# A change to a kernel

A Trainium2 kernel in Tile. Each change is traced through the code before it is run; then its result is given, and at the end why.

## The inputs

From the reference program:

~~~python
D_MODEL = 1024
BATCH = 1
SEQ = 512
DEPTH = 1
SSM_GROUP_CH = 16
SSM_WIDTH = D_MODEL // 2
SSM_GROUPS = SSM_WIDTH // SSM_GROUP_CH
SSM_STATE = 64
DT_MIN = 1e-3
DT_MAX = 1e-1
GMLP_WIDTH = D_MODEL // 2
GMLP_HEADS = 8
GMLP_HEAD_DIM = GMLP_WIDTH // GMLP_HEADS
CHUNK = 128
PROJ_WIDTH = SSM_WIDTH + 2 * GMLP_WIDTH + 2 * D_MODEL
N_EXPERTS = 32
TOP_K = 4
D_EXPERT = D_MODEL
SWIGLU_LIMIT = 7.0
SWIGLU_ALPHA = 1.702
ROUTE_BLOCK = 128
N_MOD = 6
EPS = 1e-6
kernel_name = 'hybrid_s5_gmlp_moe_block'
_first_inputs = setup_inputs
_narrow_inputs = setup_inputs
~~~

The reference program's inputs, by name, type and shape:

~~~text
x: float32 [1, 512, 1024]
c: float32 [1, 1024]
ada_w: float32 [1, 1024, 6144]
ada_b: float32 [1, 6144]
norm1_g: float32 [1, 1024]
w_in: float32 [1, 1024, 3584]
ssm_a_re: float32 [1, 32, 64]
ssm_a_im: float32 [1, 32, 64]
ssm_log_dt: float32 [1, 32]
ssm_b_re: float32 [1, 32, 64, 16]
ssm_b_im: float32 [1, 32, 64, 16]
ssm_c_re: float32 [1, 32, 16, 64]
ssm_c_im: float32 [1, 32, 16, 64]
ssm_d: float32 [1, 512]
ssm_glu_w: float32 [1, 512, 512]
ssm_glu_b: float32 [1, 512]
w_branch_a: float32 [1, 512, 1024]
gmlp_ln_g: float32 [1, 512]
gmlp_ln_b: float32 [1, 512]
gmlp_ws: float32 [1, 8, 128, 128]
gmlp_bs: float32 [1, 8, 128]
w_branch_b: float32 [1, 512, 1024]
w_out: float32 [1, 1024, 1024]
norm2_g: float32 [1, 1024]
router_w: float32 [1, 1024, 32]
router_b: float32 [1, 32]
moe_w_in: float32 [1, 32, 1024, 2048]
moe_b_in: float32 [1, 32, 2048]
moe_w_out: float32 [1, 32, 1024, 1024]
moe_b_out: float32 [1, 32, 1024]
final_g: float32 [1024]
~~~

## The kernel

This version passes the check below. Parts that the changes do not touch are left out, as marked.

~~~python
import math
from contextlib import ExitStack, nullcontext
import concourse.bass as bass
import concourse.tile as tile
from concourse import mybir
from concourse.bass import ds
from concourse._compat import with_exitstack
F32 = mybir.dt.float32
F32R = mybir.dt.float32r
BF16 = mybir.dt.bfloat16
I32 = mybir.dt.int32
U32 = mybir.dt.uint32
AF = mybir.ActivationFunctionType
OP = mybir.AluOpType
MAGIC = 12582912.0
TWO_PI_A = 6.28125
TWO_PI_B = 0.0019350051879882812
TWO_PI_C = 2.0 * math.pi - TWO_PI_A - TWO_PI_B
INV_TWO_PI = 1.0 / (2.0 * math.pi)
LN2_A = 0.693359375
LN2_B = math.log(2.0) - LN2_A
EPS = 1e-6
RSQRT_MAGIC = 1597463007.0
S, D = 512, 1024
NE, TOPK, DE = 32, 4, 1024
SLOT = 32
NBMAX = S // SLOT
LIMIT, ALPHA = 7.0, 1.702
def dap(src, offset, dims):
    return bass.AP(tensor=src.tensor, offset=src.offset + offset, ap=dims)
@with_exitstack
def tile_hybrid_block(ctx: ExitStack, tc: tile.TileContext, x, c, ada_w, ada_b, norm1_g, w_in,
# ... lines 33 to 37 left out
    v, sc, pe, gp = nc.vector, nc.scalar, nc.tensor, nc.gpsimd
    PS = bass.MemoryType.PSUM
    const = ctx.enter_context(tc.tile_pool(name="const", bufs=1))
    big = ctx.enter_context(tc.tile_pool(name="big", bufs=nh))
    dram = ctx.enter_context(tc.tile_pool(name="dram", bufs=1, space=bass.MemoryType.DRAM))
    front = ExitStack()
    sm = front.enter_context(tc.tile_pool(name="sm", bufs=1))
    sst = ExitStack()
    ssm = sst.enter_context(tc.tile_pool(name="ssm", bufs=1, side="right"))
    wst = ExitStack()
    wsp = wst.enter_context(tc.tile_pool(name="wsp", bufs=3))
    psg = front.enter_context(tc.tile_pool(name="psg", bufs=4, space=PS))
    psm = front.enter_context(tc.tile_pool(name="psm", bufs=4, space=PS))
    def H(shape, dt=F32, name="h"):
        return big.tile(shape, dt, tag="H", name=name)
    def G():
        return psg.tile([128, 512], F32, tag="g", name="g")
    def M():
        return psm.tile([128, 512], F32, tag="m", name="m")
    def dump(name, ap):
        if dbg is not None and name in dbg:
            gp.dma_start(dbg[name], ap)
    jp = sm.tile([128, 128], I32, name="jp")
    gp.iota(jp, pattern=[[1, 128]], base=0, channel_multiplier=-1)
    ident = const.tile([128, 128], F32, name="ident")
    v.tensor_scalar(ident, jp, 0.0, None, op0=OP.is_equal)
    halfpi = const.tile([128, 1], F32, name="halfpi")
    v.memset(halfpi, math.pi / 2)
    iota_c = sm.tile([128, 128], F32, name="iota_c")
    gp.iota(iota_c, pattern=[[1, 128]], base=0, channel_multiplier=0,
            allow_small_or_imprecise_dtypes=True)
    cR = sm.tile([8, 128], F32, name="cR")
    nc.sync.dma_start(cR, dap(c, 0, [[128, 8], [1, 128]]))
    def quarter_rows(src, offset, eng):
        t = wsp.tile([128, 256], F32, tag="rb", bufs=3, name="rb")
        for q in range(4):
            eng.dma_start(t[32 * q:32 * q + 32, :], dap(src, offset + 256 * q, [[0, 32], [1, 256]]))
        return t
    r_b1 = quarter_rows(ada_b, 1024, nc.scalar)
    r_b0 = quarter_rows(ada_b, 0, nc.scalar)
    r_g1 = quarter_rows(norm1_g, 0, nc.scalar)
    def ada_load(vec):
        t = []
        for kk in range(4):
            w = H([128, 2, 1024], name="adaw")
            nc.sync.dma_start(w, dap(ada_w, 2 * kk * 128 * 6144 + vec * 1024,
                                     [[6144, 128], [128 * 6144, 2], [1, 1024]]))
            t.append(w)
        return t
    xt = []
    for i in range(2):
# ... lines 89 to 102 left out
    def wload(src, width, k0, nk, col):
        w = H([128, nk, 512], name="wraw")
        nc.sync.dma_start(w, dap(src, k0 * 128 * width + col,
                                 [[width, 128], [128 * width, nk], [1, 512]]))
        return w
    def wloads(src, width, K, col):
        return [wload(src, width, k0, 4, col) for k0 in range(0, K, 4)]
    raw_in = [wloads(w_in, 3584, 8, 512 * g) for g in range(3)]
    rt = ssm.tile([128, 128], F32, name="rt")
    v.memset(rt, 0.0)
    sml = ssm.tile([128, 34], F32, name="sml")
# ... lines 114 to 123 left out
    def rsqrt_of(dst, ms, pool, n):
        t = pool.tile([128, n], F32, tag="rs_t", bufs=2, name="rs_t")
        u = pool.tile([128, n], F32, tag="rs_u", bufs=2, name="rs_u")
        v.tensor_scalar(t, ms, EPS, None, op0=OP.add)
        v.tensor_scalar(dst.bitcast(I32), t.bitcast(I32), -0.5, RSQRT_MAGIC, op0=OP.mult, op1=OP.add)
        for _ in range(3):
            v.tensor_mul(u, dst, dst)
            v.tensor_mul(u, u, t)
            v.tensor_scalar(u, u, -0.5, 1.5, op0=OP.mult, op1=OP.add)
            v.tensor_mul(dst, dst, u)
    ssq8, ssq = sm.tile([128, 2, 4], F32, name="ssq8"), sm.tile([128, 4], F32, name="ssq")
# ... lines 135 to 139 left out
    rstd1 = sm.tile([128, 4], F32, name="rstd1")
# ... lines 141 to 144 left out
    def split(dst_hi, dst_lo, src, lo=v):
        sc.activation(dst_hi, src, AF.Copy)
        lo.tensor_sub(dst_lo, src, dst_hi)
    def tt(shape, name):
        return ssm.tile([128] + list(shape), F32, name=name)
# ... lines 150 to 153 left out
    are, aim = cols[:, 0:16], cols[:, 16:32]
    keep = sm.tile([128, 12], F32, name="keep")
# ... lines 156 to 161 left out
    v.tensor_scalar(kk_, kk_, MAGIC, None, op0=OP.subtract)
    v.tensor_scalar(kk_, kk_, -1000.0, 1000.0, op0=OP.max, op1=OP.min)
    v.scalar_tensor_tensor(ff_, kk_, -LN2_A, ldt, op0=OP.mult, op1=OP.add)
    v.scalar_tensor_tensor(ff_, kk_, -LN2_B, ff_, op0=OP.mult, op1=OP.add)
    v.tensor_scalar(ff_, ff_, -1.0, 1.0, op0=OP.max, op1=OP.min)
    pw = tt([16], "pw")
    v.tensor_scalar(pw, ff_, 1.0 / 5040.0, None, op0=OP.mult)
    for n in (720.0, 120.0, 24.0, 6.0, 2.0, 1.0):
        v.scalar_tensor_tensor(pw, pw, 1.0 / n, ff_, op0=OP.add, op1=OP.mult)
    v.tensor_scalar(kk_, kk_, -127.0, 127.0, op0=OP.max, op1=OP.min)
    v.tensor_scalar(kk_, kk_, 127.0, 8388608.0, op0=OP.add, op1=OP.mult)
    ki = ssm.tile([128, 16], I32, name="ki")
# ... lines 174 to 179 left out
    def reduce_angle(dst, src, kt):
        v.tensor_scalar(kt, src, INV_TWO_PI, MAGIC, op0=OP.mult, op1=OP.add)
        v.tensor_scalar(kt, kt, MAGIC, None, op0=OP.subtract)
        v.scalar_tensor_tensor(dst, kt, -TWO_PI_A, src, op0=OP.mult, op1=OP.add)
        v.scalar_tensor_tensor(dst, kt, -TWO_PI_B, dst, op0=OP.mult, op1=OP.add)
        v.scalar_tensor_tensor(dst, kt, -TWO_PI_C, dst, op0=OP.mult, op1=OP.add)
        v.tensor_scalar(dst, dst, -math.pi, math.pi, op0=OP.max, op1=OP.min)
    r1 = tt([16], "r1")
    reduce_angle(r1, th, t1)
    em, ta = tt([16], "em"), tt([16], "ta")
    v.tensor_scalar(ta, aa, -100.0, 100.0, op0=OP.max, op1=OP.min)
    v.tensor_scalar(ta, ta, 1.0 / 64.0, None, op0=OP.mult)
    v.tensor_scalar(em, ta, 1.0 / math.factorial(13), None, op0=OP.mult)
# ... lines 193 to 203 left out
    LB = tt([2, 4, 16], "LB")
    LC = tt([2, 4, 16], "LC")
# ... lines 206 to 209 left out
    def cmul(dr, di, ar, ai, br, bi, p, q):
        v.tensor_mul(p, ar, br)
        v.tensor_mul(q, ai, bi)
        v.tensor_sub(dr, p, q)
        v.tensor_mul(p, ar, bi)
        v.tensor_mul(q, ai, br)
        v.tensor_add(di, p, q)
# ... lines 217 to 239 left out
    CB = tt([2, 4, 16], "CB")
# ... lines 241 to 256 left out
    cT = sm.tile([128, 8], F32, name="cT")
    sc.activation(cT, cps[:, 0:8], AF.Silu)
    cTr = sm.tile([128, 8, 32], F32, name="cTr")
    v.tensor_copy(cTr, cT.unsqueeze(2).to_broadcast([128, 8, 32]))
    def ada_vec(vec, w):
        ps = M()
        for k in range(8):
            for q in range(4):
                pe.matmul(ps[32 * q:32 * q + 32, 0:256], cTr[:, k, :],
                          w[k // 2][:, k % 2, 256 * q:256 * q + 256], start=(k == 0), stop=(k == 7))
        return ps
    def to_cols(row, name):
        ps = M()
        for j in range(2):
            pe.transpose(ps[:, 128 * j:128 * j + 128], row[:, 128 * j:128 * j + 128], ident)
        col = sm.tile([128, 8], F32, name=name)
        v.tensor_copy(col.rearrange("p (q j) -> p q j", j=2),
                      ps[:, 0:256].rearrange("p (j q r) -> p q j r", j=2, q=4)[:, :, :, 0])
        return col
    with tc.high_priority():
        rv = wsp.tile([128, 512], F32, tag="t2", bufs=2, name="rv")[:, 0:256]
        ps = ada_vec(1, ada1)
        v.scalar_tensor_tensor(rv, ps[:, 0:256], 1.0, r_b1, op0=OP.add, op1=OP.add)
        rv1 = wsp.tile([128, 512], F32, tag="t2", bufs=2, name="rv")[:, 0:256]
        v.tensor_mul(rv1, rv, r_g1)
        a1 = to_cols(rv1, "a1")
        rv = wsp.tile([128, 512], F32, tag="t2", bufs=2, name="rv")[:, 0:256]
# ... lines 284 to 288 left out
        for k in range(8):
# ... lines 290 to 293 left out
            h32 = wsp.tile([128, 512], F32, tag="t2", bufs=2, name="h32")
# ... lines 295 to 299 left out
    def product(src, width, col, acts, channel_major, evac, staggered=False, raws=None, lo=v):
        K = len(acts)
# ... lines 302 to 304 left out
        def step(kp, m):
            whi, wlo = ws[kp]
            ms = slice(128 * m, 128 * m + 128)
            for kk in range(2):
                k = 2 * kp + kk
# ... lines 310 to 317 left out
        for kp in range(K // 2):
            raw = raws[kp // 2][:, 2 * (kp % 2):2 * (kp % 2) + 2, :]
            whi = wsp.tile([128, 2, 512], F32R, tag="whi", name="whi")
            wlo = wsp.tile([128, 2, 512], F32R, tag="wlo", name="wlo")
# ... lines 322 to 331 left out
    us = dram.tile([512, 4, 128], F32, name="us")
    zs = dram.tile([512, 4, 128], F32, name="zs")
    def evac_u(m, ps):
        t = wsp.tile([128, 4, 128], F32, tag="t2", bufs=2, name="uT")
        sc.activation(t, ps.rearrange("p (c t) -> p t c", t=4), AF.Copy)
        gp.dma_start(us[128 * m:128 * m + 128], t)
# ... lines 338 to 346 left out
    def expand(dre, dim, coef, xre, xim, tmp, k0, neg):
        def cc(i):
            return coef[:, i, :, k0:k0 + 4].rearrange("p t k -> p k t").unsqueeze(3).to_broadcast([128, 4, 4, 16])
        def xx(a_):
            return a_[:, k0:k0 + 4].unsqueeze(2).to_broadcast([128, 4, 4, 16])
        re, im, p, q = [tmp[:, n].rearrange("p (k t h) -> p k t h", k=4, t=4) for n in range(4)]
        v.tensor_mul(p, cc(0), xx(xre))
# ... lines 354 to 367 left out
    kps = psm.tile([128, 512], F32, tag="m", name="kps")
    BT = [H([128, 16, 128], name="BT") for _ in range(2)]
# ... lines 370 to 383 left out
    pidx = ssm.tile([128, 4], F32, name="pidx")
    pi = sm.tile([128, 2], I32, name="pi")
# ... lines 386 to 397 left out
    IM = H([128, 16, 4, 32], name="IM")
# ... lines 399 to 401 left out
    CC = [H([128, 16, 128], name="CC") for _ in range(2)]
    for qd in range(4):
        ex = H([128, 2, 4, 256], name="ex")
        qs = slice(4 * qd, 4 * qd + 4)
        expand(CC[0][:, qs], CC[1][:, qs], LC, csel[:, 0], csel[:, 1], ex[:, 1], 4 * qd, True)
    ct, st = H([128, 16, 128], name="ct"), H([128, 16, 128], name="st")
# ... lines 408 to 410 left out
    for pr in range(16):
        v.scalar_tensor_tensor(st[:, pr], iota_c, phh[:, pr:pr + 1], ct[:, pr], op0=OP.mult, op1=OP.subtract)
        v.scalar_tensor_tensor(st[:, pr], iota_c, phl[:, pr:pr + 1], st[:, pr], op0=OP.mult, op1=OP.add)
    v.tensor_scalar(st, st, -0.5, 0.5, op0=OP.max, op1=OP.min)
    sc.activation(ct, st, AF.Abs)
    sc.activation(ct, ct, AF.Sin, scale=-6.2831845, bias=halfpi)
# ... lines 417 to 426 left out
    U = H([128, 16, 128], name="U")
# ... lines 428 to 431 left out
    for qd in range(4):
# ... lines 433 to 447 left out
        for a in range(2):
            for j in range(4):
                js = slice(128 * j, 128 * j + 128)
                v.tensor_tensor_scan(wk[:, 2 + a, js], e4[:, k0 + j:k0 + j + 1].to_broadcast([128, 128]),
                                     wk[:, a, js], 0.0, op0=OP.mult, op1=OP.add)
        ss = wsp.tile([128, 2, 4, 129], F32, tag="ss", bufs=1, name="ss")
        v.memset(ss[:, :, :, 0:1], 0.0)
# ... lines 455 to 479 left out
    if upto < 2:
        wst.close()
        sst.close()
        front.close()
        return
    sig = {}
    def gate(g, half, lo):
        sig[g, half] = t = H([128, 4, 512], name="sig")
        product(w_in, 3584, 1536 + 1024 * g + 512 * half, hT, True,
                lambda m, ps, t=t: sc.activation(t[:, m], ps, AF.Sigmoid), lo=lo)
    rows4 = dram.tile([4, 1024], F32, name="rows4")
    def ada_row(vec, r):
        rb_ = quarter_rows(ada_b, 1024 * vec, gp)
        ps = ada_vec(vec, ada_load(vec))
        rv = wsp.tile([128, 512], F32, tag="t2", bufs=2, name="rv")[:, 0:256]
        if vec == 4:
            g2_ = quarter_rows(norm2_g, 0, gp)
            v.scalar_tensor_tensor(rv, ps[:, 0:256], 1.0, rb_, op0=OP.add, op1=OP.add)
            v.tensor_mul(rv, rv, g2_)
        else:
            v.tensor_add(rv, ps[:, 0:256], rb_)
        gp.dma_start(dap(rows4, 1024 * r, [[256, 4], [1, 256]]), rv[0:128:32, :])
# ... lines 502 to 516 left out
    bst, mv = sm.tile([128, 4, 6], F32, name="bst"), sm.tile([128, 4, 2], F32, name="mv")
# ... lines 518 to 520 left out
    rstdv = sm.tile([128, 4], F32, name="rstdv")
# ... lines 522 to 526 left out
    for hh in range(4):
        ps = M()
        for j in range(2):
            hd = 2 * hh + j
            hs = slice(64 * hd, 64 * hd + 64)
            o = ps[:, 256 * j:256 * j + 256].rearrange("p (n c) -> p n c", n=4)
            pe.matmul(o, wsr[:, 1, hd], gv[:, :, hs], start=True, stop=True)
# ... lines 534 to 547 left out
    mc = ctx.enter_context(tc.tile_pool(name="mc", bufs=1, side="right", reuse_waits="tile"))
# ... lines 549 to 559 left out
    qsel = mc.tile([128, 3, 128], F32, bufs=1, name="qsel")
    esel = mc.tile([128, 16], F32, bufs=1, name="esel")
# ... lines 562 to 584 left out
    def evac_glu(m, ps):
        t = wsp.tile([128, 512], F32, tag="t2", bufs=2, name="gs")
        sc.activation(t, ps, AF.Sigmoid, bias=glu_bc[:, m:m + 1])
        v.tensor_mul(zt[:, m], t, zt[:, m])
        split(ahi[:, m], alo[:, m], zt[:, m])
# ... lines 590 to 593 left out
    mlo = [H([128, 4, 512], F32R, name="mlo") for _ in range(2)]
    aT = [(ahi[:, k], alo[:, k]) for k in range(4)]
    for half in range(2):
        def evac_a(m, ps, half=half):
            t = sig[0, half][:, m]
            tv = t.rearrange("p (c t) -> p c t", t=4)
            v.tensor_mul(tv, ps.rearrange("p (t c) -> p c t", t=4), tv)
            mm = wsp.tile([128, 512], F32, tag="t2", bufs=2, name="mm")
            v.tensor_add(mm, t, sig[1, half][:, m])
            split(mhi[half][:, m], mlo[half][:, m], mm)
            if half == 0 and m == 0:
                dump("m0", mm)
        product(w_branch_a, 1024, 512 * half, aT, True, evac_a, raws=raw_a[half])
    mT = [(mhi[k // 4][:, k % 4], mlo[k // 4][:, k % 4]) for k in range(8)]
    W = {}
    def weight_loads():
        for e in range(n_exp):
            W[e] = ([], [])
            for k in range(8):
                t = H([128, 2, 1024], name="wi")
                nc.sync.dma_start(t, dap(moe_w_in, (e * 1024 + 128 * k) * 2048, [[2048, 128], [1, 2048]]))
                W[e][0].append(t)
# ... lines 616 to 623 left out
    def prefetch(upto_):
        while loaded[0] < upto_ and next(loads, 1) is None:
            loaded[0] += 1
# ... lines 627 to 635 left out
    gate2q = mc.tile([128, 256], F32, bufs=1, name="gate2q")
    gate2h = mc.tile([128, 512], F32, bufs=1, name="gate2h")
    for q in range(4):
        nc.scalar.dma_start(gate2q[32 * q:32 * q + 32], dap(rows4, 3072 + 256 * q, [[0, 32], [1, 256]]))
    for q in range(2):
        nc.scalar.dma_start(gate2h[64 * q:64 * q + 64], dap(rows4, 3072 + 512 * q, [[0, 64], [1, 512]]))
    acc = dram.tile([S + 64, 1024], F32, name="acc")
    hrow = dram.tile([S, 1024], F32, name="hrow")
    acc4, acc2 = acc.rearrange("t (q d) -> (t q) d", q=4), acc.rearrange("t (q d) -> (t q) d", q=2)
    hrow4, hrow2 = hrow.rearrange("t (q d) -> (t q) d", q=4), hrow.rearrange("t (q d) -> (t q) d", q=2)
    misc = H([128, 2048], name="misc")
    zrow, mk16 = misc[:, 0:512], misc[:, 1024:1536].rearrange("p (a e) -> p a e", e=32)
    prod16 = misc[:, 1536:2048].rearrange("p (a e) -> p a e", e=32)
    gp.memset(zrow, 0.0)
    gp.dma_start(dap(acc, S * 1024, [[512, 128], [1, 512]]), zrow)
    rw = misc[:, 512:768].rearrange("p (k e) -> p k e", k=8)
    gp.dma_start(rw, dap(router_w, 0, [[32, 128], [128 * 32, 8], [1, 32]]))
    rb = misc[:, 768:800]
    gp.dma_start(rb, dap(router_b, 0, [[0, 128], [1, 32]]))
    tri = sm.tile([128, 128], BF16, name="tri")
    v.tensor_scalar(tri, jp, 0.0, None, op0=OP.is_gt)
    ones = sm.tile([128, 128], BF16, name="ones")
    v.memset(ones, 1.0)
    pidf = sm.tile([128, 3], F32, name="pidf")
    pii = sm.tile([128, 2], I32, name="pii")
    v.tensor_scalar(pii[:, 0:1], pi[:, 0:1], 5, None, op0=OP.arith_shift_right)
    v.tensor_scalar(pii[:, 1:2], pi[:, 0:1], 6, None, op0=OP.arith_shift_right)
    v.tensor_copy(pidf[:, 0:1], pi[:, 0:1])
    v.tensor_copy(pidf[:, 1:3], pii)
    ptok, pq, pj2 = [pidf[:, n:n + 1] for n in range(3)]
    offs = mc.tile([128, 4], F32, name="offs")
    v.tensor_scalar(offs[:, 0:1], pq, -4.0, None, op0=OP.add)
    v.tensor_sub(offs[:, 1:2], ptok, pq)
    v.tensor_scalar(offs[:, 1:2], offs[:, 1:2], float(4 * S + 4), None, op0=OP.add)
    v.tensor_scalar(offs[:, 2:3], pj2, -2.0, None, op0=OP.add)
    v.tensor_sub(offs[:, 3:4], ptok, pj2)
    v.tensor_scalar(offs[:, 3:4], offs[:, 3:4], float(2 * S + 2), None, op0=OP.add)
    iota_r = misc[:, 800:928]
    rvt = H([128, 2048], F32R, name="rvt")
    rv = rvt[:, 0:1536].rearrange("p (a n e) -> p a n e", n=3, e=32)
    rep64 = sm.tile([128, 128], F32R, name="rep64")
    rep32 = [rvt[:, 1536 + 128 * j:1664 + 128 * j] for j in range(4)]
    gp.iota(iota_r, pattern=[[0, 2], [1, 64]], base=0, channel_multiplier=0,
            allow_small_or_imprecise_dtypes=True)
    v.tensor_scalar(rep64, iota_r, ptok, None, op0=OP.is_equal)
    gp.iota(iota_r, pattern=[[0, 4], [1, 32]], base=0, channel_multiplier=0,
            allow_small_or_imprecise_dtypes=True)
    for j in range(4):
        v.tensor_scalar(rep32[j], iota_r, 32.0 * j, ptok, op0=OP.add, op1=OP.is_equal)
    tok4 = sm.tile([128, 4, 4], F32, name="tok4")
    for i in range(4):
        v.tensor_scalar(tok4[:, i], ptok.to_broadcast([128, 4]), float(128 * i + 1), None, op0=OP.add)
    oh = H([128, 16, 128], F32R, name="oh")
    h2s = [H([128, 2, 1024], name="h2") for _ in range(2)]
    h2t = H([128, 2, 1024], name="h2t")
    ssq2, rstd2 = sm.tile([128, 2, 4], F32, name="ssq2"), sm.tile([128, 4], F32, name="rstd2")
    lg = sm.tile([128, 4, 32], F32, name="lg")
    m8, i8 = sm.tile([128, 4, 8], F32, name="m8"), sm.tile([128, 4, 8], U32, name="i8")
    def squares(i, j):
        sc.activation(misc[:, 1024 + 512 * (i % 2):1536 + 512 * (i % 2)], x2[i // 2][:, i % 2, 512 * j:512 * j + 512],
                      AF.Square, scale=1.0 / 32.0, accum_out=ssq2[:, j, i:i + 1])
    def evac_o(half):
        def f(m, ps):
            hs = slice(512 * half, 512 * half + 512)
            t = wsp.tile([128, 512], F32, tag="t2", bufs=2, name="og")
            v.tensor_mul(t, ps, gate1[:, hs])
            xx = x2[m // 2][:, m % 2, hs]
            v.tensor_add(xx, t, xx)
            if half:
                token_tile(m)
            else:
                squares(m, 0)
        return f
    def token_tile(i):
        prefetch(pf[i])
        xx = x2[i // 2][:, i % 2]
        gp.dma_start(acc[128 * i:128 * i + 128], xx)
        squares(i, 1)
        t, u = [sm.tile([128, 1], F32, tag=n, bufs=2, name=n) for n in ("rs1", "rs2")]
        y = rstd2[:, i:i + 1]
        v.tensor_scalar(t, ssq2[:, 0, i:i + 1], ssq2[:, 1, i:i + 1], EPS, op0=OP.add, op1=OP.add)
        v.tensor_scalar(y.bitcast(I32), t.bitcast(I32), -0.5, RSQRT_MAGIC, op0=OP.mult, op1=OP.add)
        v.tensor_scalar(t, t, -0.5, None, op0=OP.mult)
        for _ in range(3):
            v.tensor_scalar(u, y, y, t, op0=OP.mult, op1=OP.mult)
            v.scalar_tensor_tensor(y, u, 1.5, y, op0=OP.add, op1=OP.mult)
        h2, hT_ = h2s[i // 2][:, i % 2], h2t[:, i % 2]
        for j in range(2):
            js = slice(512 * j, 512 * j + 512)
            v.scalar_tensor_tensor(h2[:, js], xx[:, js], y, g2row[:, js], op0=OP.mult, op1=OP.mult)
            (gp if i < 3 else v).tensor_add(h2[:, js], h2[:, js], sh2row[:, js])
            ps = M()
            for k in range(4):
                pe.transpose(ps[:, 128 * k:128 * k + 128], h2[:, 512 * j + 128 * k:512 * j + 128 * k + 128], ident)
            sc.activation(hT_[:, js], ps, AF.Copy)
        gp.dma_start(hrow[128 * i:128 * i + 128], h2)
        lps = M()
        for k in range(8):
            pe.matmul(lps[:, 0:32], hT_[:, 128 * k:128 * k + 128], rw[:, k], start=(k == 0), stop=(k == 7))
        v.tensor_add(lg[:, i], lps[:, 0:32], rb)
        v.max(m8[:, i], lg[:, i])
        v.max_index(i8[:, i], m8[:, i], lg[:, i])
    product(w_out, 1024, 0, mT, False, evac_o(0), raws=raw_o)
    product(w_out, 1024, 512, mT, False, evac_o(1), staggered=True)
    dump("x2", x2[0][:, 0])
    wst.close()
    idf = sm.tile([128, 16], F32, name="idf")
    v.tensor_copy(idf.rearrange("p (i k) -> p i k", k=4), i8[:, :, 0:4])
    i32 = iota_c[:, 0:32].unsqueeze(1).to_broadcast([128, 16, 32])
    v.tensor_tensor(mk16, idf.unsqueeze(2).to_broadcast([128, 16, 32]), i32, op=OP.is_equal)
    msk = sm.tile([128, 4, 32], BF16, name="msk")
    with nc.allow_low_precision("sums of four zeros or ones"):
        v.reduce_sum(msk, mk16.rearrange("p (i k) e -> p i e k", k=4), axis=mybir.AxisListType.X)
    pps, cps = M(), M()
    for i in range(4):
        o = pps[:, 32 * i:32 * i + 32]
        pe.matmul(o, tri, msk[:, i], start=True, stop=(i == 0))
        for j in range(i):
            pe.matmul(o, ones, msk[:, j], start=False, stop=(j == i - 1))
    for j in range(4):
        pe.matmul(cps[:, 0:32], ones, msk[:, j], start=(j == 0), stop=(j == 3))
    v.tensor_mul(prod16.rearrange("p (i k) e -> p i k e", k=4), mk16.rearrange("p (i k) e -> p i k e", k=4),
                 pps[:, 0:128].rearrange("p (i e) -> p i e", e=32).unsqueeze(2).to_broadcast([128, 4, 4, 32]))
    pos = mc.tile([128, 16], F32, name="pos")
    v.reduce_sum(pos, prod16, axis=mybir.AxisListType.X)
    ex_, wsum = sm.tile([128, 4, 4], F32, name="ex_"), sm.tile([128, 4], F32, name="wsum")
    v.tensor_sub(ex_, m8[:, :, 0:4], m8[:, :, 0:1].to_broadcast([128, 4, 4]))
    sc.activation(ex_, ex_, AF.Exp)
    v.reduce_sum(wsum, ex_, axis=mybir.AxisListType.X)
    v.reciprocal(wsum, wsum)
    v.tensor_mul(ex_, ex_, wsum.unsqueeze(2).to_broadcast([128, 4, 4]))
    whl = sm.tile([128, 2, 16], F32R, name="whl")
    exf = ex_.rearrange("p i k -> p (i k)")
    v.tensor_copy(whl[:, 0], exf)
    v.tensor_sub(whl[:, 1], exf, whl[:, 0].bitcast(F32))
    for n, val in enumerate((tok4.rearrange("p i k -> p (i k)"), whl[:, 0].bitcast(F32), whl[:, 1].bitcast(F32))):
        v.tensor_mul(rv[:, :, n], mk16, val.unsqueeze(2).to_broadcast([128, 16, 32]))
    rt = ctx.enter_context(tc.tile_pool(name="rt", bufs=1, side="right", reuse_waits="tile"))
    tab0 = rt.tile([128, 32, 3, 3], I32, name="tab0")
    tabl = rt.tile([128, 32, NBMAX - 4, 3], I32, name="tabl")
    nbt = rt.tile([1, 32], I32, name="nbt")
    nbf = sm.tile([1, 32], F32, name="nbf")
    v.tensor_scalar(nbf, cps[0:1, 0:32], 1.0 / SLOT, (SLOT - 1) / (2.0 * SLOT), op0=OP.mult, op1=OP.add)
    v.tensor_scalar(nbf, nbf, MAGIC, MAGIC, op0=OP.add, op1=OP.subtract)
    v.tensor_copy(nbt, nbf)
    def slots(ch, io, ps_, pool):
        t = ps_()
        for n in range(16):
            v.tensor_scalar(oh[:, n], io, float(128 * ch), pos[:, n:n + 1], op0=OP.add, op1=OP.is_equal)
            pe.matmul(t[:, 0:96], oh[:, n], rv[:, n].rearrange("p a e -> p (a e)"), start=(n == 0), stop=(n == 15))
        r = pool.tile([128, 96], F32R, tag="slt", bufs=1, name="slt")
        sc.activation(r, t[:, 0:96], AF.Copy)
        return r
    def tables(r, reps, tab, halves, ps_, pool):
        N = len(reps)
        ps = ps_()
        for n, rep in enumerate(reps):
            pe.matmul(ps[:, 96 * n:96 * n + 96], rep, r, start=True, stop=True)
        pv = ps[:, 0:96 * N].rearrange("p (n v e) -> p n v e", n=N, v=3)
        iv, em = [pool.tile([128, 4, 32], F32, tag=n, bufs=1, name=n)[:, 0:N] for n in ("iv", "em")]
        tv = tab.rearrange("p e n w -> p n e w")
        parts = ([(slice(0, 1), 2.0, 2)] if halves else []) + [(slice(int(halves), N), 4.0, 0)]
        v.tensor_scalar(em, pv[:, :, 0], 0.0, None, op0=OP.is_equal)
        for sl, mul, o in parts:
            v.tensor_scalar(iv[:, sl], pv[:, sl, 0], mul, offs[:, o:o + 1], op0=OP.mult, op1=OP.add)
        v.scalar_tensor_tensor(tv[:, :, :, 0], em, 8192.0, iv, op0=OP.mult, op1=OP.add)
        for sl, mul, o in parts:
            v.scalar_tensor_tensor(tv[:, sl, :, 1], em[:, sl], offs[:, o + 1:o + 2], iv[:, sl], op0=OP.mult, op1=OP.add)
        v.reduce_sum(tv[:, :, :, 2].bitcast(F32), pv[:, :, 1:3].rearrange("p n v e -> p n e v"),
                     axis=mybir.AxisListType.X)
    xab = [rt.tile([128, 512], F32, name=f"xab{a}") for a in range(2)]
    xcd = [[rt.tile([128, 256], F32, name=f"xcd{a}{b}") for b in range(2)] for a in range(2)]
    xlo = rt.tile([128, 256], F32, name="xlo")
    for t in xab + xcd[0] + xcd[1] + [xlo]:
        gp.memset(t, 0.0)
    iota_l = misc[:, 1536:1664]
    v.tensor_copy(iota_l, iota_c)
    tables(slots(0, iota_c, M, sm), [rep64, rep32[2], rep32[3]], tab0, True, M, sm)
    if upto < 3:
        front.close()
        return
    front.close()
    mo = ctx.enter_context(tc.tile_pool(name="mo", bufs=2, reuse_waits="tile"))
    pab = ctx.enter_context(tc.tile_pool(name="pab", bufs=1, space=PS, reuse_waits="tile"))
    pcd = ctx.enter_context(tc.tile_pool(name="pcd", bufs=2, space=PS, reuse_waits="tile"))
    pst = ctx.enter_context(tc.tile_pool(name="pst", bufs=2, space=PS, reuse_waits="tile"))
    def PT():
        return pst.tile([128, 512], F32, tag="pt", name="pt")
    def gather(dst, rows_, idx, n):
        gp.indirect_dma_start(out=dst, out_offset=None, in_=rows_,
                              in_offset=bass.IndirectOffsetOnAxis(ap=idx, axis=0),
                              bounds_check=n * S - 1, oob_is_err=False)
    def gather_all(e):
        gather(xab[e % 2], hrow2, tab0[:, e, 0, 0:1], 2)
        for b in range(2):
            gather(xcd[e % 2][b], hrow4, tab0[:, e, 1 + b, 0:1], 4)
    def transposed(src, n, tag, bufs):
        ps = PT()
        for j in range(n):
            pe.transpose(ps[:, 128 * j:128 * j + 128], src[:, 128 * j:128 * j + 128], ident)
        t = mo.tile([128, n, 128], F32, tag=tag, bufs=bufs, name=tag)
        sc.activation(t.rearrange("p a b -> p (a b)"), ps[:, 0:128 * n], AF.Copy)
        return t
    def swiglu(g, u, act, sg):
        v.tensor_scalar(g, g, LIMIT, None, op0=OP.min)
        sc.activation(sg, g, AF.Sigmoid, scale=ALPHA)
        v.tensor_scalar(u, u, -LIMIT, LIMIT, op0=OP.max, op1=OP.min)
        v.tensor_mul(sg, g, sg)
        v.scalar_tensor_tensor(act, u, 1.0, sg, op0=OP.add, op1=OP.mult)
    def biased(o, s_, n, cols_, first=True):
        return pe.matmul(o, s_, bhl[:, n, cols_], start=first, stop=False)
    def ab_up(xT, wi, sel, n):
        p = pab.tile([128, 2, 512], F32, tag="pu", name="pu")
        for u in range(2):
            m = biased(p[:, u], sel[:, 1 + u], n, slice(0, 512))
            if u == 0:
                tc.keep_in_program_order(m)
        for k, u in [(k, u) for k in range(4) for u in range(2)] + [(k, u) for u in range(2) for k in range(4, 8)]:
            for g in range(2):
                pe.matmul(p[64 * g:64 * g + 64, u, :].rearrange("p (a b) -> p a b", a=2),
                          xT[:, k % 4, 64 * (k // 4):64 * (k // 4) + 64],
                          wi[k][:, :, 512 * g + 256 * u:512 * g + 256 * u + 256], start=False, stop=(k == 7))
        return p
    def ab_down(aT, wo, sel, n):
        p = pab.tile([128, 512], F32, tag="pd", name="pd")
        for u in range(2):
            biased(p[:, 256 * u:256 * u + 256], sel[:, 1 + u], n, slice(512, 768), u == 0)
        for i, k in enumerate((0, 1, 4, 5, 2, 3, 6, 7)):
            g_, j_ = divmod(k, 4)
            for g in range(2):
                pe.matmul(p[64 * g:64 * g + 64, :], aT[j_ // 2][:, j_ % 2, 64 * g_:64 * g_ + 64],
                          wo[k // 2][:, k % 2, 512 * g:512 * g + 512], start=False, stop=(i == 7))
        return p
    def PC():
        return pcd.tile([128, 512], F32, tag="pc", name="pc")
    def c_up(x_, act, wi, sel, n):
        xT, p = transposed(x_, 2, "xc", 2), PC()
        biased(p, sel[:, 0], n, slice(0, 512))
        for k in range(8):
            for g in range(4):
                pe.matmul(p[32 * g:32 * g + 32, :].rearrange("p (a b) -> p a b", a=2),
                          xT[:, k % 2, 32 * (k // 2):32 * (k // 2) + 32], wi[k][:, :, 256 * g:256 * g + 256],
                          start=False, stop=(k == 7))
        sg = mo.tile([128, 256], F32, tag="sg", bufs=2, name="sg")
        swiglu(p[:, 0:256], p[:, 256:512], act, sg)
    def c_down(act, wo, sel, n, row):
        aT, p = transposed(act, 2, "ac", 2), PC()
        biased(p[:, 0:256], sel[:, 0], n, slice(512, 768))
        for k in range(8):
            for g in range(4):
                pe.matmul(p[32 * g:32 * g + 32, 0:256], aT[:, k % 2, 32 * (k // 2):32 * (k // 2) + 32],
                          wo[k // 2][:, k % 2, 256 * g:256 * g + 256], start=False, stop=(k == 7))
        y = mo.tile([128, 256], F32, tag="yc", bufs=2, name="yc")
        v.scalar_tensor_tensor(y, p[:, 0:256], row[:, 2:3].bitcast(F32), gate2q, op0=OP.mult, op1=OP.mult)
        give(y, acc4, row[:, 1:2])
    def give(y, rows_, icol):
        gp.indirect_dma_start(out=rows_, out_offset=bass.IndirectOffsetOnAxis(ap=icol, axis=0),
                              in_=y, in_offset=None, compute_op=OP.add)
    def late_cols(e, ib):
        t = mo.tile([128, 3], I32, tag="lc", bufs=1, name="lc")
        v.tensor_copy(t, tabl[:, e, ds(ib - 4, 1), :].rearrange("p o w -> p (o w)"))
        return t
    late = dram.tile([NBMAX, 128, 256], F32, name="late")
    def of(ib):
        return late[ds(ib, 1)].rearrange("o p d -> (o p) d")
    gather_all(0)
    for ch in range(1, 4):
        tables(slots(ch, iota_l, PT, mo), rep32, tabl[:, :, 4 * ch - 4:4 * ch], False, PT, mo)
    if dbg is not None:
        dump("nbf", nbf)
        for n_, t_, w_ in (("tab0", tab0, 288), ("tabl", tabl, 1152)):
            if n_ in dbg:
                td = h2s[0].rearrange("p a b -> p (a b)")[:, 0:w_]
                tr_ = t_.rearrange("p e n w -> p (e n) w")
                for w2 in range(3):
                    v.tensor_copy(td.rearrange("p (m w) -> p m w", w=3)[:, :, w2],
                                  tr_[:, :, w2].bitcast(F32) if w2 == 2 else tr_[:, :, w2])
                dump(n_, td)
        if "hrow" in dbg:
            gp.dma_start(h2s[1][:, 0], hrow[0:128])
            dump("hrow", h2s[1][:, 0])
    prefetch(24)
    for e in range(n_exp):
        wi, wo = W[e]
        if e + 1 < n_exp:
            gather_all(e + 1)
        n = e // 16
        nb = nc.values_load(nbt[0:1, e:e + 1], min_val=0, max_val=NBMAX)
        sel = mo.tile([128, 3, 128], F32R, tag="sel", bufs=2, name="sel")
        v.tensor_scalar(sel, qsel, esel[:, e % 16:e % 16 + 1], None, op0=OP.mult)
        xT = transposed(xab[e % 2], 4, "xab", 1)
        x_ = xcd[e % 2] + [xlo]
        rows_ = [tab0[:, e, 1], tab0[:, e, 2], tabl[:, e, 0]]
        act = [mo.tile([128, 256], F32, tag=f"act{b}", bufs=1, name="act") for b in range(3)]
        def up(b):
            if b == 2:
                gather(xlo, hrow4, rows_[2][:, 0:1], 4)
            c_up(x_[b], act[b], wi, sel, n)
        def up_late():
            with tc.For_i(5, nb, 1) as ib:
                gather(xlo, hrow4, late_cols(e, ib)[:, 0:1], 4)
                al = mo.tile([128, 256], F32, tag="yc", bufs=2, name="al")
                c_up(xlo, al, wi, sel, n)
                gp.dma_start(of(ib), al)
        def down(b):
            c_down(act[b], wo, sel, n, rows_[b])
        def down_late():
            with tc.For_i(5, nb, 1) as ib:
                al = mo.tile([128, 256], F32, tag="yc", bufs=2, name="al")
                gp.dma_start(al, of(ib))
                c_down(al, wo, sel, n, late_cols(e, ib))
        def more(f, late_f, b=0):
            with tc.If(nb > b + 2):
                if b < 3:
                    f(b)
                    more(f, late_f, b + 1)
                else:
                    late_f()
        p = ab_up(xT, wi, sel, n)
        ab = mo.tile([128, 512], F32, tag="ab", bufs=1, name="ab")
        sg = mo.tile([128, 512], F32, tag="sab", bufs=1, name="sab")
        for j in range(2):
            js = slice(256 * j, 256 * j + 256)
            swiglu(p[:, j, 0:256], p[:, j, 256:512], ab[:, js], sg[:, js])
        more(up, up_late)
        aT = [transposed(ab[:, 256 * j:256 * j + 256], 2, "aab", 2) for j in range(2)]
        pd = ab_down(aT, wo, sel, n)
        yo = mo.tile([128, 512], F32, tag="yab", bufs=1, name="yab")
        v.scalar_tensor_tensor(yo, pd, tab0[:, e, 0, 2:3].bitcast(F32), gate2h, op0=OP.mult, op1=OP.mult)
        give(yo, acc2, tab0[:, e, 0, 1:2])
        more(down, down_late)
        if e + 2 < n_exp:
            prefetch(12 * (e + 3))
    fg = H([128, 1024], name="fg")
    nc.sync.dma_start(fg, dap(final_g, 0, [[0, 128], [1, 1024]]))
    fs, fr = mo.tile([128, 4], F32, bufs=1, name="fs"), mo.tile([128, 4], F32, bufs=1, name="fr")
    for i in range(4):
        t = H([128, 2, 1024], name="fin")
        nc.sync.dma_start(t[:, 0], acc[128 * i:128 * i + 128])
        sc.activation(t[:, 1], t[:, 0], AF.Square, scale=1.0 / 32.0, accum_out=fs[:, i:i + 1])
        rsqrt_of(fr[:, i:i + 1], fs[:, i:i + 1], mo, 1)
        v.scalar_tensor_tensor(t[:, 1], t[:, 0], fr[:, i:i + 1], fg, op0=OP.mult, op1=OP.mult)
        nc.sync.dma_start(dap(out, i * 128 * 1024, [[1024, 128], [1, 1024]]), t[:, 1])
_INS = ['x', 'c', 'ada_w', 'ada_b', 'norm1_g', 'w_in', 'ssm_a_re', 'ssm_a_im', 'ssm_log_dt',
        'ssm_b_re', 'ssm_b_im', 'ssm_c_re', 'ssm_c_im', 'ssm_d', 'ssm_glu_w', 'ssm_glu_b',
        'w_branch_a', 'gmlp_ln_g', 'gmlp_ln_b', 'gmlp_ws', 'gmlp_bs', 'w_branch_b', 'w_out',
        'norm2_g', 'router_w', 'router_b', 'moe_w_in', 'moe_b_in', 'moe_w_out', 'moe_b_out',
        'final_g']
def kernel(**inputs):
    import numpy as np
    import concourse.bacc as bacc
    from concourse.bass_utils import run_bass_kernel_spmd
    nc = bacc.Bacc("TRN2", target_bir_lowering=False, num_devices=1)
    arrays, args = {}, []
    for name in _INS:
        a = np.ascontiguousarray(inputs[name])
        arrays[f"in_{name}"] = a
        args.append(nc.dram_tensor(f"in_{name}", a.shape, mybir.dt.from_np(a.dtype),
                                   kind="ExternalInput").ap())
    args.append(nc.dram_tensor("out", (1, S, D), F32, kind="ExternalOutput").ap())
    with tile.TileContext(nc) as tc:
        tile_hybrid_block(tc, *args)
    r = run_bass_kernel_spmd(nc, [arrays], core_ids=[0])
    return r.results[0]["out"]
~~~

## The check

Each version is built for the chip and then run in the instruction-level simulator with its race detector on. The run must end, and the outputs must be finite and agree with the reference within bounds. A version can fail by a data race, a semaphore race, a deadlock, NaN or inf, wrong values, a read of memory that it has not written, or a refusal by the build. The simulator fills memory that was never written with NaN and refuses most reads of bytes that still belong to an earlier tile. Tile gives a tile its slot at its first write; tiles of one tag take their slots in the order in which the code first writes them, while other ready work may be reordered; a deadlock over slots is found when the kernel is built. The race detector takes semaphore waits and drains, with what follows from them, as order. Queue order serves between TensorE's matmuls and transposes, except in the row-tile case below; on another engine it does not order a compute instruction's write after an earlier compute instruction's read, whatever the distance. It also counts as data races, when nothing orders them, two engines on one PSUM bank and 32-partition quadrant, reads included; two matmuls from different row tiles of one tiling mode into one bank and quadrant; and two Pool instructions in which different Q7 cores both read or both write the same 16 partitions, the cores being counted from each operand's start partition. A wait on an engine's compute instruction covers its earlier compute instructions. Most reads of SBUF or PSUM bytes last written under another tensor's name are refused, padding included.

## Change 1, to the kernel above

~~~diff
--- before.py
+++ after.py
@@ -836,23 +836,26 @@
         t = mo.tile([128, n, 128], F32, tag=tag, bufs=bufs, name=tag)
         sc.activation(t.rearrange("p a b -> p (a b)"), ps[:, 0:128 * n], AF.Copy)
         return t
-    def swiglu(g, u, act, sg):
-        v.tensor_scalar(g, g, LIMIT, None, op0=OP.min)
+    def swiglu(p, tag, bufs, bufs_out=1):
+        g, u, sg = [mo.tile([128, 256], F32, tag=t + tag, bufs=bufs, name=t) for t in ("g", "u", "s")]
+        act = mo.tile([128, 256], F32, tag="act" + tag, bufs=bufs_out, name="act")
+        v.tensor_scalar(g, p[:, 0:256], LIMIT, None, op0=OP.min)
         sc.activation(sg, g, AF.Sigmoid, scale=ALPHA)
-        v.tensor_scalar(u, u, -LIMIT, LIMIT, op0=OP.max, op1=OP.min)
-        v.tensor_mul(sg, g, sg)
-        v.scalar_tensor_tensor(act, u, 1.0, sg, op0=OP.add, op1=OP.mult)
+        v.tensor_scalar(u, p[:, 256:512], -LIMIT, LIMIT, op0=OP.max, op1=OP.min)
+        v.tensor_mul(g, g, sg)
+        v.scalar_tensor_tensor(act, u, 1.0, g, op0=OP.add, op1=OP.mult)
+        return act
     def biased(o, s_, n, cols_, first=True):
         return pe.matmul(o, s_, bhl[:, n, cols_], start=first, stop=False)
     def ab_up(xT, wi, sel, n):
-        p = pab.tile([128, 2, 512], F32, tag="pu", name="pu")
+        p = [pab.tile([128, 512], F32, tag=f"pu{u}", name="pu") for u in range(2)]
         for u in range(2):
-            m = biased(p[:, u], sel[:, 1 + u], n, slice(0, 512))
+            m = biased(p[u], sel[:, 1 + u], n, slice(0, 512))
             if u == 0:
                 tc.keep_in_program_order(m)
         for k, u in [(k, u) for k in range(4) for u in range(2)] + [(k, u) for u in range(2) for k in range(4, 8)]:
             for g in range(2):
-                pe.matmul(p[64 * g:64 * g + 64, u, :].rearrange("p (a b) -> p a b", a=2),
+                pe.matmul(p[u][64 * g:64 * g + 64, :].rearrange("p (a b) -> p a b", a=2),
                           xT[:, k % 4, 64 * (k // 4):64 * (k // 4) + 64],
                           wi[k][:, :, 512 * g + 256 * u:512 * g + 256 * u + 256], start=False, stop=(k == 7))
         return p
@@ -868,7 +871,7 @@
         return p
     def PC():
         return pcd.tile([128, 512], F32, tag="pc", name="pc")
-    def c_up(x_, act, wi, sel, n):
+    def c_up(x_, wi, sel, n):
         xT, p = transposed(x_, 2, "xc", 2), PC()
         biased(p, sel[:, 0], n, slice(0, 512))
         for k in range(8):
@@ -876,8 +879,7 @@
                 pe.matmul(p[32 * g:32 * g + 32, :].rearrange("p (a b) -> p a b", a=2),
                           xT[:, k % 2, 32 * (k // 2):32 * (k // 2) + 32], wi[k][:, :, 256 * g:256 * g + 256],
                           start=False, stop=(k == 7))
-        sg = mo.tile([128, 256], F32, tag="sg", bufs=2, name="sg")
-        swiglu(p[:, 0:256], p[:, 256:512], act, sg)
+        return swiglu(p, "c", 1, 3)
     def c_down(act, wo, sel, n, row):
         aT, p = transposed(act, 2, "ac", 2), PC()
         biased(p[:, 0:256], sel[:, 0], n, slice(512, 768))
@@ -926,17 +928,15 @@
         xT = transposed(xab[e % 2], 4, "xab", 1)
         x_ = xcd[e % 2] + [xlo]
         rows_ = [tab0[:, e, 1], tab0[:, e, 2], tabl[:, e, 0]]
-        act = [mo.tile([128, 256], F32, tag=f"act{b}", bufs=1, name="act") for b in range(3)]
+        act = [None] * 3
         def up(b):
             if b == 2:
                 gather(xlo, hrow4, rows_[2][:, 0:1], 4)
-            c_up(x_[b], act[b], wi, sel, n)
+            act[b] = c_up(x_[b], wi, sel, n)
         def up_late():
             with tc.For_i(5, nb, 1) as ib:
                 gather(xlo, hrow4, late_cols(e, ib)[:, 0:1], 4)
-                al = mo.tile([128, 256], F32, tag="yc", bufs=2, name="al")
-                c_up(xlo, al, wi, sel, n)
-                gp.dma_start(of(ib), al)
+                gp.dma_start(of(ib), c_up(xlo, wi, sel, n))
         def down(b):
             c_down(act[b], wo, sel, n, rows_[b])
         def down_late():
@@ -952,13 +952,9 @@
                 else:
                     late_f()
         p = ab_up(xT, wi, sel, n)
-        ab = mo.tile([128, 512], F32, tag="ab", bufs=1, name="ab")
-        sg = mo.tile([128, 512], F32, tag="sab", bufs=1, name="sab")
-        for j in range(2):
-            js = slice(256 * j, 256 * j + 256)
-            swiglu(p[:, j, 0:256], p[:, j, 256:512], ab[:, js], sg[:, js])
+        ab = [swiglu(t, "ab", 1, 2) for t in p]
         more(up, up_late)
-        aT = [transposed(ab[:, 256 * j:256 * j + 256], 2, "aab", 2) for j in range(2)]
+        aT = [transposed(ab[j], 2, "aab", 2) for j in range(2)]
         pd = ab_down(aT, wo, sel, n)
         yo = mo.tile([128, 512], F32, tag="yab", bufs=1, name="yab")
         v.scalar_tensor_tensor(yo, pd, tab0[:, e, 0, 2:3].bitcast(F32), gate2h, op0=OP.mult, op1=OP.mult)
~~~

### Trace

1. The diff, hunk by hunk.
 - `swiglu`: takes a PSUM tile `p`, allocates `g`, `u`, `s` [128, 256] in `mo` (tags `gab/uab/sab` or `gc/uc/sc`, bufs 1) and `act` (tag `actab` bufs 2, or `actc` bufs 3), and returns `act`.
 - `ab_up`: the two-bank tile `pu` becomes two one-bank tiles, tags `pu0`, `pu1`.
 - `c_up`: loses its `act` argument and returns `swiglu(p, "c", 1, 3)`.
 - `up`: stores the returned tile in `act[b]`.
 - `up_late`: the output tile moves from tag `yc` to whatever `c_up` returns.
 - Body: `ab` becomes a list of two tiles; `transposed(ab[j], 2, ...)` reads them.

2. `swiglu` operands. `v.tensor_scalar(g, p[:, 0:256], LIMIT, None, op0=OP.min)` reads PSUM and writes SBUF, one tensor input. `sc.activation(sg, g, AF.Sigmoid, ...)` goes SBUF to SBUF. `v.tensor_scalar(u, p[:, 256:512], ...)` reads PSUM once. `v.tensor_mul(g, g, sg)` and the last `scalar_tensor_tensor` have two SBUF inputs, both from partition 0. No Pool instruction touches PSUM. Everything is legal, and ScalarE no longer reads the PSUM bank here at all.

3. Is any byte of `g`, `u`, `sg` or `act` read before it is written? `g` is fully written over 256 columns before the activation reads it, `sg` before `tensor_mul`, `u` before the last line, `act` by the last line over all 256 columns. The in-place `tensor_mul(g, g, sg)` follows the activation that read `g`; it also reads `sg`, which that activation wrote, so the wait on it covers the earlier read of `g`. Closed.

4. Slots of the one-buffer scratch tags. In `ab = [swiglu(t, "ab", 1, 2) for t in p]`, the trip for u=0 writes `g`, and its last reader is the final line of that trip. The trip for u=1 writes the second `gab` after that release. No reader of the first `g`, `u` or `sg` sits after the second trip, so there is no cycle. The `c` tags behave alike: each `c_up` finishes with them before the next.

5. PSUM in `ab_up`. Formerly `pu` took 2 banks and `pd` 1; now `pu0`, `pu1`, `pd` take 3. With `pcd` 2 and `pst` 2 the sum is 7 of 8 banks. Each matmul output `p[u][64 * g:64 * g + 64, :]` is 64 partitions x 512 fp32 = 2048 bytes, one bank. `biased` for u=0 and u=1 both have start true, and each clears its own bank, covering all four quadrants. The following matmuls have `start=False` and `stop=(k == 7)`. The k/u order is unchanged: (0,0),(0,1),...,(3,1), then u=0 for k 4 to 7, then u=1. VectorE reads of `pu0` may overlap TensorE writes into `pu1`, which is a different bank. Closed.

6. Slots of `actab`. Expert 0 allocates two tiles; both are read by `transposed(ab[j], ...)` before expert 1 writes its first. Bufs 2 holds both at once through `more(up, up_late)`. Expert 1's first write waits for a transpose that comes earlier in program order. That order has no cycle.

7. Slots of `actc`. What lives when? `more(up, up_late)` opens `tc.If(nb > 2)`, runs `up(0)`; inside it `tc.If(nb > 3)`, `up(1)`; inside it `tc.If(nb > 4)`, `up(2)`; inside it `tc.If(nb > 5)`, `up_late()`. All of this is traced whatever `nb` turns out to be at run time.
 - `up(0)`: `act[0] = c_up(...)`, first write takes slot 1 of `actc`.
 - `up(1)`: `act[1]`, slot 2.
 - `up(2)`: `act[2]`, slot 3.
 - `up_late`: `gp.dma_start(of(ib), c_up(xlo, wi, sel, n))`, a fourth `actc` tile, first written by the last line of `swiglu` in the loop body.
 The tag has `bufs_out` = 3.

8. Can one of the three slots be free by the time of the fourth? The readers of `act[0]`, `act[1]` and `act[2]` are in `down(b)`: `c_down(act[b], wo, sel, n, rows_[b])`, whose `transposed(act, 2, "ac", 2)` reads them. `more(down, down_late)` stands after `more(up, up_late)` and after `ab_down`, `yo` and `give`. A release depends on every accessor, so no slot is freed before `down(0)` has run.

9. Could the scheduler bring `down(0)` forward? An If block is scheduled as a discrete unit, with nothing outside it interleaved inside. The fourth `actc` write is inside the block opened by `tc.If(nb > 2)` of the up pass; the readers that would release a slot are inside the second such block. The down block also reads `act[b]` written in the up block, so it must follow it. Hence the up block needs a slot freed by the down block, and the down block needs the up block finished. This is a cycle, present in the first expert.

10. Did the earlier form avoid it? There the late output was `al = mo.tile(..., tag="yc", bufs=2, name="al")`, while `act0`, `act1`, `act2` had one slot each. `al` was read by `gp.dma_start(of(ib), al)` at once and released within the loop. The new shared tag removes that separation: 3 long-lived tiles plus 1 short-lived one need 4 slots.

11. Does the run-time value of `nb` matter? With 512 tokens and 4 of 32 experts, the mean is 64 tokens per expert, so `nb` is commonly 2 or 3 and rarely above 5. Allocation happens when the kernel is built, though, so a branch never taken still has to obtain its slot.

12. Remaining places. The `dma_start` source in `up_late` is a [128, 256] tile, and `of(ib)` has the same shape. `down_late` still loads its own `al` from `late`, tag `yc`. The tags `gab`, `uab`, `gc`, `uc`, `sc` and `actab` collide with none printed. SBUF in `mo` per partition: before, `sg` 2 KiB + `act0..2` 3 + `ab` 2 + `sab` 2 = 9 KiB; after, 3 + 3 + 3 + 2 = 11 KiB. The growth is 2 KiB, and the total cannot be formed with `nh` left out.

13. Weighing. Arithmetic, PSUM banks and initialisation hold up. The one fault is the fourth `actc` tile against three live slots, certain on every schedule and met while slots are allotted in the build, before any value can be computed. A space refusal from 2 KiB of growth is a remote alternative. The forecast is a deadlock over slots of tag `actc`.

Verdict before the run: it deadlocks (chance of passing: 4 in 100).

### Result

The version deadlocked.

~~~text
DeadlockException: Deadlock detected!
Tile act_3588 (needed by I-3545, BassTileConditionalBlock from kernel.py::948) is waiting for a slot of tag 'actc' of pool 'mo' (bufs=3); only 1 of that tag's slots is held (by act_3539), but this control-flow block can't start until as many are free as its body uses.
If the tiles on a line above must be live at the same time, raise bufs= for their tag or give some of them another tag.
  line 992, in kernel: with tile.TileContext(nc) as tc:
~~~

## Why change 1 failed

Another version passed the same check. Against the failing version:

~~~diff
--- before.py
+++ after.py
@@ -836,9 +836,9 @@
         t = mo.tile([128, n, 128], F32, tag=tag, bufs=bufs, name=tag)
         sc.activation(t.rearrange("p a b -> p (a b)"), ps[:, 0:128 * n], AF.Copy)
         return t
-    def swiglu(p, tag, bufs, bufs_out=1):
-        g, u, sg = [mo.tile([128, 256], F32, tag=t + tag, bufs=bufs, name=t) for t in ("g", "u", "s")]
-        act = mo.tile([128, 256], F32, tag="act" + tag, bufs=bufs_out, name="act")
+    def swiglu(p, tag, act_tag, act_bufs):
+        g, u, sg = [mo.tile([128, 256], F32, tag=t + tag, bufs=1, name=t) for t in ("g", "u", "s")]
+        act = mo.tile([128, 256], F32, tag=act_tag, bufs=act_bufs, name="act")
         v.tensor_scalar(g, p[:, 0:256], LIMIT, None, op0=OP.min)
         sc.activation(sg, g, AF.Sigmoid, scale=ALPHA)
         v.tensor_scalar(u, p[:, 256:512], -LIMIT, LIMIT, op0=OP.max, op1=OP.min)
@@ -871,7 +871,7 @@
         return p
     def PC():
         return pcd.tile([128, 512], F32, tag="pc", name="pc")
-    def c_up(x_, wi, sel, n):
+    def c_up(x_, wi, sel, n, out=("actc", 3)):
         xT, p = transposed(x_, 2, "xc", 2), PC()
         biased(p, sel[:, 0], n, slice(0, 512))
         for k in range(8):
@@ -879,7 +879,7 @@
                 pe.matmul(p[32 * g:32 * g + 32, :].rearrange("p (a b) -> p a b", a=2),
                           xT[:, k % 2, 32 * (k // 2):32 * (k // 2) + 32], wi[k][:, :, 256 * g:256 * g + 256],
                           start=False, stop=(k == 7))
-        return swiglu(p, "c", 1, 3)
+        return swiglu(p, "c", *out)
     def c_down(act, wo, sel, n, row):
         aT, p = transposed(act, 2, "ac", 2), PC()
         biased(p[:, 0:256], sel[:, 0], n, slice(512, 768))
@@ -936,7 +936,7 @@
         def up_late():
             with tc.For_i(5, nb, 1) as ib:
                 gather(xlo, hrow4, late_cols(e, ib)[:, 0:1], 4)
-                gp.dma_start(of(ib), c_up(xlo, wi, sel, n))
+                gp.dma_start(of(ib), c_up(xlo, wi, sel, n, ("yc", 2)))
         def down(b):
             c_down(act[b], wo, sel, n, rows_[b])
         def down_late():
@@ -952,7 +952,7 @@
                 else:
                     late_f()
         p = ab_up(xT, wi, sel, n)
-        ab = [swiglu(t, "ab", 1, 2) for t in p]
+        ab = [swiglu(t, "ab", "act", 2) for t in p]
         more(up, up_late)
         aT = [transposed(ab[j], 2, "aab", 2) for j in range(2)]
         pd = ab_down(aT, wo, sel, n)
~~~

The message reports a wait for a slot of `actc`, which has three slots. In `c_up`, `return swiglu(p, "c", 1, 3)` puts every C-block output under that tag. `act[0]`, `act[1]` and `act[2]` are read only by `c_down` in the later `more(down, down_late)`, so each keeps its slot. `gp.dma_start(of(ib), c_up(xlo, wi, sel, n))` adds a fourth tile within the same nest of Ifs: 3 + 1 = 4.

The message states the rule: a control-flow block cannot start until as many slots are free as its body uses. Likely `act_3539` is `act[0]`, and the waiting block is the nested `tc.If(nb > 3)`. Its body uses `act[1]`, `act[2]` and the late tile, three slots, while two are free. The release of `act[0]` comes only in the down pass, behind this block.

The passing kernel was protected by `tag=f"act{b}"` for the long-lived tiles and `yc` for the late output. The repair brings this back: `act_tag, act_bufs` in `swiglu`, `out=("actc", 3)` and `*out` in `c_up`, and `("yc", 2)` in `up_late`. `actc` then has three tiles for three slots, so the cause is cured. In the last hunk the `ab` tiles only get a new tag name, still with two slots.

On a chip. The build stops while the instructions are being ordered, so no program exists and nothing reaches a chip.

The trace in hindsight. The forecast was right, by the real cause. Steps 7 to 9 decided it: four `actc` tiles, three slots, and three of the tiles read only in the down pass. The counts hold when redone: 7 of 8 PSUM banks, and 9 KiB before against 11 KiB after. The message shows the build stopping earlier than steps 9 and 13 picture it: one slot held and a block waiting for its whole need, not three held and a fourth tile waiting. Step 10 named the protection that the repair restores. The result settles step 11's point that a late branch rarely taken still claims its slot. How often `nb` exceeds 5 was an estimate, not run. The space doubt of step 13 is answered by the passing version, which has the same growth.

To carry over. When a change moves a tile allocation into a helper shared by several callers, count the tiles of that tag that one control-flow block's body uses, nested Ifs and loops included, and add the others already held when it starts. The tiles of `gc`, each released before the next one is written, pass with its one slot, since none of them is held when a block starts. A short-lived output in a nested loop needs a slot beyond those of the long-lived tiles, or another tag with slots free there.
